# A change to a kernel

A Trainium2 kernel in Tile. Each change is traced through the code before it is run; then its result is given, and at the end why.

## The inputs

From the reference program:

~~~python
D_MODEL = 1024
BATCH = 1
SEQ = 1024
DEPTH = 1
D_MIX = D_MODEL
HG_WIDTH = D_MIX // 2
HG_HEADS = 4
HG_DK = HG_WIDTH // HG_HEADS
HG_DV = HG_WIDTH // HG_HEADS
HG_CHUNK = 64
POOL_WIDTH = D_MIX - HG_WIDTH
POOL_WINDOWS = (2, 4, 8, 16)
POOL_GROUPS = len(POOL_WINDOWS)
POOL_CG = POOL_WIDTH // POOL_GROUPS
IN_COLS = 4 * HG_WIDTH + POOL_WIDTH
N_EXPERTS = 64
TOP_K = 8
N_GROUP = 8
TOPK_GROUP = 4
D_EXPERT = 256
ROUTED_SCALE = 2.5
MOE_BLOCK = 128
LN_EPS = 1e-5
RMS_EPS = 1e-6
DEEPNORM_ALPHA = (2 * DEPTH) ** 0.25
DEEPNORM_BETA = (8 * DEPTH) ** -0.25
kernel_name = "hymba_hgrn2_pool_moe_deepnorm"
_first_inputs = setup_inputs
_narrow_inputs = setup_inputs
~~~

The reference program's inputs, by name, type and shape:

~~~text
x: float32 [1, 1024, 1024]
w_in: float32 [1, 1024, 2560]
hg_lb_logits: float32 [2, 512]
hg_norm_g: float32 [1, 512]
w_pool: float32 [1, 4, 128, 128]
pool_scale: float32 [1, 512]
w_out: float32 [1, 1024, 1024]
ln1_g: float32 [1, 1024]
ln1_b: float32 [1, 1024]
w_router: float32 [1, 1024, 64]
router_bias: float32 [1, 64]
w_gate: float32 [1, 64, 1024, 256]
w_up: float32 [1, 64, 1024, 256]
w_down: float32 [1, 64, 256, 1024]
ws_gate: float32 [1, 1024, 256]
ws_up: float32 [1, 1024, 256]
ws_down: float32 [1, 256, 1024]
ln2_g: float32 [1, 1024]
ln2_b: float32 [1, 1024]
~~~

## The kernel

This version passes the check below. Parts that the changes do not touch are left out, as marked.

~~~python
import itertools
import math
from contextlib import ExitStack
import concourse.bass as bass
import concourse.tile as tile
from concourse import mybir
from concourse._compat import with_exitstack
F32 = mybir.dt.float32
F32R = mybir.dt.float32r
BF16 = mybir.dt.bfloat16
I32 = mybir.dt.int32
U8 = mybir.dt.uint8
AF = mybir.ActivationFunctionType
ALU = mybir.AluOpType
P = 128
SEQ = 1024
D = 1024
NK = D // P
HEADS = 4
HALF = 512
NC4 = HALF // P
ALPHA = 2.0 ** 0.25
LN_EPS = 1e-5
RMS_EPS = 1e-6
EXPERTS = 64
FF = 256
SLOTS = 1152
DUMMY = 256
BIG = 3.0e38
CAPS = ((2, 192), (4, 176), (4, 160), (4, 152), (4, 148), (8, 144), (8, 136), (30, 128))
CAP = [cap for n, cap in CAPS for _ in range(n)]
SHARED_BY = (2, 2, 2, 4, 4, 4, 8, 8)
REST = [(c, m, P // n) for c, n in enumerate(SHARED_BY) for m in range(n)]
N_REST = len(REST)
WIDE = 152
MAX_BLOCKS = -(-(SEQ - CAP[-1]) // P)
LAST = 4
ROUTE_AT = 2
OUT0_AT = 5
ORDER = ("0 1 2 3 u3 u2 u1 u0", "0 1 u0 u1 2 3 u3 u2")
OUT_ORDER = [0, 1, 2, 4, 5, 6, 7, 3]
POP = (1, 2, 8)
XBANKS = (("lv", "pj", "mi", "pj"), ("lv", "pj"))
AT_END = (2, 3)
SLOTS_HI, SLOTS_LO, SLOTS_RAW = (5, 0), (4, 1), (3, 6)
AHEAD = 4
# ... lines 47 to 52 stand in the diff
               ln1_g, ln1_b, w_router, router_bias, w_gate, w_up, w_down, ws_gate, ws_up, ws_down, ln2_g, ln2_b, out):
    nc = tc.nc
    PSUM = bass.MemoryType.PSUM
    SP = mybir.EngineType.SP
    x, w_in, w_out, w_pool, out = x[0], w_in[0], w_out[0], w_pool[0], out[0]
    w_router, w_gate, w_up, w_down = w_router[0], w_gate[0], w_up[0], w_down[0]
    const = ctx.enter_context(tc.tile_pool(name="const", bufs=1))
    psum = ctx.enter_context(tc.tile_pool(name="psum", bufs=1, space=PSUM))
    def bank(tag, shape=(P, 512)):
        return psum.tile([P, 512], F32, tag=tag, name=tag, bufs={"pj": 4, "lv": 2, "mi": 2}[tag])
    def split(hi, lo, src, eng=None):
        last_split[0] = nc.scalar.activation(hi, src, AF.Copy)
        (eng or nc.vector).tensor_sub(lo, src, hi.bitcast(F32))
    last_mm = [None]
    last_split = [None]
    def mm3(ps, sh, sl, mh, ml, first, last):
        nc.tensor.matmul(ps, sh, mh, start=first, stop=False)
        nc.tensor.matmul(ps, sh, ml, start=False, stop=False)
        last_mm[0] = nc.tensor.matmul(ps, sl, mh, start=False, stop=last)
    def rsqrt(pool, src, n):
        y = pool.tile([P, n], F32, tag=f"rs_y{n}", name="rs_y", bufs=2)
        t = pool.tile([P, n], F32, tag=f"rs_t{n}", name="rs_t", bufs=2)
        nc.vector.tensor_scalar(t.bitcast(I32), src.bitcast(I32), 1, None, op0=ALU.logical_shift_right)
        nc.vector.tensor_scalar(y.bitcast(I32), t.bitcast(I32), -1.0, float(0x5F3759DF), op0=ALU.mult, op1=ALU.add)
        for _ in range(3):
            nc.vector.tensor_mul(t, y, y)
            nc.vector.scalar_tensor_tensor(t, t, -0.5, src, op0=ALU.mult, op1=ALU.mult)
            nc.vector.scalar_tensor_tensor(y, t, 1.5, y, op0=ALU.add, op1=ALU.mult)
# ... lines 81 to 88 left out
    rc = ctx.enter_context(tc.tile_pool(name="rc", bufs=1))
    dram = ctx.enter_context(tc.tile_pool(name="dram", bufs=1, space=bass.MemoryType.DRAM))
    tk = ctx.enter_context(tc.tile_pool(name="tk", bufs=1))
    left = ctx.enter_context(ExitStack())
    rt = ctx.enter_context(tc.tile_pool(name="rt", bufs=1, side="right"))
    right = ctx.enter_context(ExitStack())
    b1 = right.enter_context(tc.tile_pool(name="b1", bufs=1, side="right"))
    a1 = left.enter_context(tc.tile_pool(name="a1", bufs=1))
    def t2(tag, bufs, dt=F32, shape=(P, HALF)):
        return a1.tile(list(shape), dt, tag=tag, name=tag, bufs=bufs)
    def rows_tile():
        return tk.tile([P, D], F32, tag="h", name="h", bufs=4)
    def x_parts(k, n):
        t = tk.tile([P, 2 * NK * WIDE], F32R, tag="xt", name="xt", bufs=2)
# ... lines 103 to 111 left out
    nc.gpsimd.iota(jp, pattern=[[1, P]], base=0, channel_multiplier=-1)
    nc.gpsimd.tensor_scalar(ident, jp, 0.0, None, op0=ALU.is_equal)
# ... lines 114 to 120 left out
    def setup_masks():
        tcol = t2("gs", 2, I32)
        nc.gpsimd.iota(tcol[:, :P], pattern=[[1, P]], base=0, channel_multiplier=0)
        nc.gpsimd.iota(tcol[:, P:2 * P], pattern=[[0, P]], base=0, channel_multiplier=1)
# ... lines 125 to 129 left out
        for i in range(len(masks)):
            lv = float(1 << i)
            nc.vector.scalar_tensor_tensor(f[:, 2 * P:3 * P], f[:, :P], lv, f[:, P:2 * P], op0=ALU.is_ge, op1=ALU.mult)
            nc.vector.scalar_tensor_tensor(masks[i], f[:, :P], 2 * lv, f[:, 2 * P:3 * P], op0=ALU.is_lt, op1=ALU.mult)
        nc.gpsimd.iota(inv_cnt, pattern=[[1, 16]], base=1, channel_multiplier=0, allow_small_or_imprecise_dtypes=True)
        nc.vector.reciprocal(inv_cnt, inv_cnt)
    def setup_params():
        ps = bank("mi")
        nc.tensor.transpose(ps[:, :16], stage[0:16, :P], ident[0:16, 0:16])
        raw = const.tile([P, 16], F32, name="rawpar")
        nc.vector.tensor_copy(raw, ps[:, :16])
        mx = const.tile([P, 4], F32, name="mxpar")
        ex = const.tile([P, 8], F32, name="expar")
        nc.vector.tensor_max(mx, raw[:, 0:4], raw[:, 4:8])
        nc.vector.tensor_sub(ex[:, 0:4], raw[:, 0:4], mx)
        nc.vector.tensor_sub(ex[:, 4:8], raw[:, 4:8], mx)
# ... lines 146 to 149 left out
        nc.vector.tensor_scalar(par[:, OML:OML + 4], par[:, LB:LB + 4], -1.0, 1.0, op0=ALU.mult, op1=ALU.add)
        nc.vector.tensor_scalar(par[:, GN:GN + 4], raw[:, 8:12], math.sqrt(float(P)), None, op0=ALU.mult)
        nc.vector.tensor_copy(par[:, PSC:PSC + 4], raw[:, 12:16])
    wph = a1.tile([P, 4, P], F32R, name="wph")
    wpl = a1.tile([P, 4, P], F32R, name="wpl")
    def load_piece(src, shape, eng=None):
        raw = b1.tile([P, 512], F32, tag="wraw", name="wraw", bufs=3)
        hi = b1.tile([P, 512], F32R, tag="whi", name="whi", bufs=4)
        lo = b1.tile([P, 512], F32R, tag="wlo", name="wlo", bufs=4)
        nc.sync.dma_start(raw.rearrange("p (a b) -> p a b", a=shape[0]), src)
        split(hi, lo, raw, eng)
        return [t.rearrange("p (a b) -> p a b", a=shape[0]) for t in (hi, lo)]
    def in_src(kind, h, kh):
        c = {"q": 0, "f": 512, "v": 1024, "g": 1536, "u": 2048}[kind] + h * P
        return w_in[kh * 512:(kh + 1) * 512, c:c + P].rearrange("(k p) c -> p k c", p=P), (4, P)
    def out_src(n, k):
        return w_out[k * P:(k + 1) * P, n * 512:(n + 1) * 512].rearrange("(k p) c -> p k c", p=P), (1, 512)
    def order(text):
        return [step for w in text.split() for step in ([("u", int(w[1]))] if w[0] == "u" else [(k, int(w)) for k in "fqvg"])]
# ... lines 169 to 172 left out
    for hf in range(2):
        for i, (k, h) in enumerate(kinds[hf]):
            if hf == 1 and i == OUT0_AT:
                sources += [("o", 0, n, c) for _, cols in GROUPS[0] for c in OUT_ORDER for n in cols]
            sources += [("i", k, h, kh) for kh in range(2)]
    sources += [("o", 1, n, c) for _, cols in GROUPS[1] for c in OUT_ORDER for n in cols]
    pieces = []
    taken = [0]
    def prefetch():
        n = len(pieces)
        if n < len(sources):
            src = sources[n]
            pieces.append(load_piece(*(in_src(*src[1:]) if src[0] == "i" else out_src(*src[2:])), eng=nc.gpsimd if src[0] == 'o' and src[1] and src[3] % 2 else None))
# ... lines 186 to 192 left out
    def x_transposed(hf, xts):
        xh = [a1.tile([P, 4, HALF], F32R, tag="xh", name="xh", bufs=2) for _ in range(2)]
        xl = [a1.tile([P, 4, HALF], F32R, tag="xl", name="xl", bufs=2) for _ in range(2)]
        xts = xts or [load_x(hf * NC4 + t) for t in range(NC4)]
        n = 0
        for kh, t in [(kh, t) for t in range(NC4) for kh in range(2)] if hf == 0 else [(kh, t) for kh in range(2) for t in range(NC4)]:
            ps = bank(XBANKS[hf][n % len(XBANKS[hf])]).rearrange("p (a b) -> p a b", a=4)
            for k in range(4):
                nc.tensor.transpose(ps[:, k, :], xts[t][:, (kh * 4 + k) * P:(kh * 4 + k + 1) * P], ident)
# ... lines 202 to 207 left out
        ps = bank("pj")
        for kh in range(2):
# ... lines 210 to 224 left out
        nc.scalar.activation(f, sg, AF.Identity, scale=par[:, OML + h:OML + h + 1], bias=par[:, LB + h:LB + h + 1])
        k = t2("k", 2)
        nc.scalar.activation(k, f, AF.Identity, scale=-1.0, bias=ones[:, 0:1])
# ... lines 228 to 253 left out
            nc.tensor.matmul(r["ps"][c // 2][:, c % 2, :], chunks(k)[:, c, :], q[:, c, :], start=True, stop=True)
# ... lines 255 to 260 left out
    def scores_level(i, r):
        lv = 1 << i
# ... lines 263 to 311 left out
    def mixed(slot, src_fn):
# ... lines 313 to 315 left out
        lo = b1.tile([P, HALF], F32R, tag="mxl", name="mxl", bufs=8)
# ... lines 317 to 319 left out
        ps = bank("mi")
# ... lines 321 to 336 left out
    def pool_mix(hf, g, ps):
# ... lines 338 to 346 left out
        cur, base = u, 0
# ... lines 348 to 364 left out
    lng, lnb = [rt.tile([P, D], F32, tag="yc", name=name, bufs=2) for name in ("lng", "lnb")]
    def row_bcast(dst, src, eng=nc.gpsimd):
        eng.dma_start(dst, bass.AP(tensor=src.tensor, offset=src.offset, ap=[[0, P], [1, src.shape[-1]]]))
# ... lines 368 to 389 left out
    def out_project(hf, mx, groups):
        hts = {}
        after = []
        for tiles, cols in groups:
# ... lines 394 to 398 left out
            pss = {(t, n): bank("pj") for t in tiles for n in cols}
            for i, k in enumerate(OUT_ORDER):
                hi, lo = mx[k]
# ... lines 402 to 455 left out
    def drop(n):
        for i in range(min(n, len(drops))):
            with tc.issue_after(last_mm[0].ins):
                sc = drops.pop(0)()
            if i == 0:
                tc.add_manual_dep(sc.ins, last_mm[0].ins.name, mybir.DependencyInfo(mybir.DependencyClass.Sync, mybir.DependencyReason.DATA), reason="a few at a time")
# ... lines 462 to 479 left out
    slots = rt.tile([P, SEQ // P, 8], I32, name="slots")
# ... lines 481 to 489 left out
        nc.gpsimd.iota(g, pattern=[[1, 8], [-1, 8]], base=0, channel_multiplier=0, allow_small_or_imprecise_dtypes=True)
        nc.vector.tensor_scalar(lower, g, 0.0, None, op0=ALU.is_gt)
        nc.vector.tensor_add(stacked, ident[:, :EXPERTS], ident[:, EXPERTS:])
        nc.gpsimd.iota(ebase, pattern=[[SLOTS, EXPERTS]], base=1, channel_multiplier=0, allow_small_or_imprecise_dtypes=True)
        nc.gpsimd.iota(iota_e, pattern=[[1, EXPERTS]], base=0, channel_multiplier=0, allow_small_or_imprecise_dtypes=True)
# ... lines 495 to 505 left out
    def rtile(tag, shape, dt=F32):
# ... lines 507 to 512 left out
        return rt.tile([P, 2] + shape, dt, tag=tag, name=tag, bufs=1)
# ... lines 514 to 524 left out
        for kh in range(2):
# ... lines 526 to 574 left out
    def slots_of(t0, chosen):
# ... lines 576 to 602 left out
        base = rtile("eq", [EXPERTS])
# ... lines 604 to 609 left out
    def gates(t0, placed, t, j, out):
        code, c8, wt, _ = placed
        nc.vector.scalar_tensor_tensor(out, code[:, t, :], c8[:, t, j:j + 1], wt[:, t, :], op0=ALU.is_equal, op1=ALU.mult,
                                       accum_out=pairs[:, t0 + t, j, 1:2])
    def send(t0, placed):
        scr = rtile("wscr", [EXPERTS])
# ... lines 616 to 626 left out
    def list_up(t0, placed, ps, sels, first, last):
        code, c8, wt, pos = placed
        for t in range(2):
            for j in range(8):
                sel = sels[j % len(sels)]
                at = cp.tile([P, LISTED], F32, tag="at", name="at", bufs=2)
# ... lines 633 to 647 left out
    idx_a = rc.tile([P, EXPERTS], I32, name="idx_a")
# ... lines 649 to 722 left out
    def slot(tag, n, shape, dt, early=False):
        if not early:
            turns[tag] = turns.get(tag, -1) + 1
        pool, bufs = (wp, n[0]) if early or turns[tag] % sum(n) >= n[1] else (cp, n[1])
        return pool.tile([P, shape], dt, tag=tag, name=tag, bufs=bufs)
    sent = []
    def load_piece_of(w, j, early=False, into=None, wide=False):
        raw = into or [slot("raw", SLOTS_RAW, 1024, F32, early) for _ in range(2)]
        for q in range(2):
            if j < 2:
                src = w[q].rearrange("(p k) f -> p (k f)", k=NK)[:, j * 1024:(j + 1) * 1024]
            else:
                src = w[2].rearrange("(j p) f -> j p f" if wide else "(p j) f -> j p f", j=2)[q]
# ... lines 736 to 739 left out
    def split_halves(raw, eng=None, early=False):
# ... lines 741 to 754 left out
    xT = x_transposed(0, x_first)
# ... lines 756 to 759 left out
    def setup_later(after):
        z = rows_tile()
        first = nc.gpsimd.memset(z, 0.0)
        tc.add_manual_dep(first.ins, after.name, mybir.DependencyInfo(mybir.DependencyClass.Sync, mybir.DependencyReason.DATA), reason="the loads that the start needs come first")
# ... lines 764 to 776 left out
    def head_parts(hf, h, r):
        def lv(*idx):
# ... lines 779 to 788 left out
    for hf in range(2):
        if hf:
            xT = x_transposed(1, [])
        r = {}
        for i, (kind, h) in enumerate(kinds[hf]):
# ... lines 794 to 817 left out
            for _ in range(POP[1] if len(pend) > POP[2] else POP[0]):
                if pend:
                    pend.pop(0)()
            if kind == "g":
                pend += head_parts(hf, h, r)
    while pend:
        pend.pop(0)()
    drop(len(drops))
    left.close()
    wp = left.enter_context(tc.tile_pool(name="wp", bufs=1))
# ... lines 828 to 833 left out
    cp = right.enter_context(tc.tile_pool(name="cp", bufs=1, side="right"))
    made = rt.tile([P, D], F32, tag="yc", name="made", bufs=2)
    kept = made[:, :2 * LISTED].rearrange("p (s o) -> p s o", o=2)
# ... lines 837 to 839 left out
    nc.gpsimd.iota(seats, pattern=[[1, LISTED]], base=SEQ, channel_multiplier=0, allow_small_or_imprecise_dtypes=True)
    for q in range(2):
        read = nc.gpsimd.dma_start(kept[q * EXPERTS:(q + 1) * EXPERTS], table.rearrange("(e s) o -> e s o", s=SLOTS)[:, 0:LISTED, :])
        for sc in scatters:
            tc.add_manual_dep(read.ins, sc.ins.name, mybir.DependencyInfo(mybir.DependencyClass.Sync, mybir.DependencyReason.DATA), reason="the lists are read whole")
    listed = bank("pj")[:, :LISTED]
# ... lines 846 to 849 left out
    nc.vector.tensor_scalar(empty, cnt, float(SEQ), None, op0=ALU.add)
    nc.vector.scalar_tensor_tensor(lists[:EXPERTS], seats[:EXPERTS], empty[:EXPERTS], seats[:EXPERTS], op0=ALU.is_ge, op1=ALU.mult)
    nc.vector.tensor_add(kept[:EXPERTS, :, 0], kept[:EXPERTS, :, 0], lists[:EXPERTS])
    list_up(late[1][0], placed, listed, sels, False, True)
    for q in range(2):
        e = slice(q * EXPERTS, (q + 1) * EXPERTS)
        nc.vector.tensor_add(lists[e], listed[e], kept[e, :, q])
    rank_tables(perm)
    with tc.issue_after(placed_at[0].ins):
        count_blocks(counts)
    def gather(g, idx):
        nc.gpsimd.indirect_dma_start(out=g, out_offset=None, in_=h_ext[:, :], in_offset=bass.IndirectOffsetOnAxis(ap=idx, axis=0))
        return g
    def extra_rows():
        return cp.tile([P, D], F32, tag="xg", name="xg", bufs=3)
    def transposed(g, n, put):
        gv = g.rearrange("p (m k) -> p k m", k=NK)
        for kh in range(2):
            ps = bank("lv").rearrange("p (k t) -> p k t", k=4)[:, :, :n]
            for k in range(4):
                nc.tensor.transpose(ps[:, k, :], gv[:n, kh * 4 + k, :], ident[:n, :n])
            put(kh, ps)
    def tokens_a(g, n):
        xh, xl = split_tiles(NK, n)
        transposed(g, n, lambda kh, ps: split(xh[:, kh * 4:kh * 4 + 4], xl[:, kh * 4:kh * 4 + 4], ps))
        return xh, xl
    def tokens_c(g, n):
        xc = [rt.tile([P, NK * P], F32R, tag="xc", name="xc", bufs=2) for _ in range(2)]
        views = [x.rearrange("p (m k s t) -> p s k m t", k=NK, s=2, t=n) for x in xc]
        def put(kh, ps):
            for i, v in enumerate(views):
                split(*[v[:, s, kh * 4:kh * 4 + 4] for s in range(2)], ps[:, :, 64 * i:64 * i + 64].rearrange("p k (m t) -> p k m t", t=n))
        transposed(g, P, put)
        return [v[:, i] for v in [x.rearrange("p (m k s t) -> p m k s t", k=NK, s=2, t=n) for x in xc] for i in range(64 // n)]
    def d_w(pieces, j, n):
        return [t[:, j * D + n * 512:j * D + (n + 1) * 512] for t in pieces[2]]
    def swiglu(pg, pu, gate, n):
        sg = wp.tile([P, FF], F32, tag="sg", name="sg", bufs=2)
        nc.scalar.activation(sg[:n], pg, AF.Silu)
        h = wp.tile([P, FF], F32, tag="hh", name="hh", bufs=2)
        if gate is None:
            nc.vector.tensor_mul(h[:n], sg[:n], pu)
        else:
            nc.vector.scalar_tensor_tensor(h[:n], sg[:n], gate[:n], pu, op0=ALU.mult, op1=ALU.mult)
        return h
    def h_transposed(h, n):
        ps = bank("mi")
# ... lines 897 to 904 left out
    class UnitA:
        n = P
        pg = None
        def x(self, k):
            return [t[:, k, :] for t in self.xT]
        def y_tile(self):
            return cp.tile([P, D], F32, tag="ya", name="ya", bufs=2)
        def products(self, part):
            for k in range(NK // 2 * part, NK // 2 * (part + 1)):
                wh, wl = gu_w(self.w, k)
                mm3(self.pg[:self.n], *self.x(k), wh, wl, k == 0, k == NK - 1)
        def gate_up(self, part):
            if part == 0:
                self.pg = self.pg or bank("pj")
            self.products(part)
            if part:
                self.h = swiglu(self.pg[:self.n, :FF], self.pg[:self.n, FF:], self.gate, self.n)
        def turn(self):
            n = self.n
            ph = h_transposed(self.h, n)
            hT = [t[:, :2 * n] for t in h_tiles()]
            split(*hT, ph)
            self.hT = [t.rearrange("p (j t) -> p j t", j=2) for t in hT]
        def down(self):
            y = self.y_tile()
            for n in range(2):
                ps = bank("pj")
                for j in range(2):
                    wh, wl = d_w(self.w, j, n)
                    mm3(ps[:self.n], self.hT[0][:, j, :], self.hT[1][:, j, :], wh, wl, j == 0, j == 1)
                self.take_y(y[:self.n, n * 512:(n + 1) * 512], ps[:self.n], n)
            self.store(y)
    class Shared(UnitA):
# ... lines 938 to 940 left out
        def load(self):
            self.g = extra_rows()
            nc.sync.dma_start(self.g, h_ext[self.t * P:(self.t + 1) * P, :])
        def tokens(self):
            self.xT = tokens_a(self.g, self.n)
        def y_tile(self):
            return self.g
        def take_y(self, y, ps, n):
            nc.vector.scalar_tensor_tensor(y, self.g[:, n * 512:(n + 1) * 512], ALPHA, ps, op0=ALU.mult, op1=ALU.add)
        def store(self, y):
            nc.sync.dma_start(acc[self.t * P:(self.t + 1) * P, :], y)
    class SharedHeld(Shared):
        def load(self):
            self.g, self.held = h_parts[self.t]
            self.pg = ahead.get(self.t)
        def products(self, part):
            if self.t not in ahead:
                super().products(part)
        def tokens(self):
            pass
        def x(self, k):
            return self.held[k]
        def gate_up(self, part):
# ... lines 964 to 975 stand in the diff
            self.n = min(CAP[r], P)
        def load(self):
            self.g = rows_tile()
            gather(self.g[:self.n], idx_a[:self.n, self.r:self.r + 1])
        def tokens(self):
            self.xT = tokens_a(self.g, self.n)
            self.gate = gate_a[:self.n, self.r:self.r + 1]
        def take_y(self, y, ps, n):
# ... lines 984 to 989 stand in the diff
            self.c, self.m, self.n = REST[r]
            self.lead = lead if self.m else self
        def load(self):
            if self.m == 0:
                self.g = gather(extra_rows(), idx_c[:, self.c:self.c + 1])
        def tokens(self):
            if self.m == 0:
                self.xc = tokens_c(self.g, self.n)
            self.xT = self.lead.xc[self.m]
            self.gate = gate_s[:, self.r:self.r + 1]
        def gate_up(self, part):
            n = self.n
            if part == 0:
                self.pg = bank("pj")
            pg = self.pg
            for k in range(NK // 2 * part, NK // 2 * (part + 1)):
                wh, wl = gu_w(self.w, k)
                x = self.xT[:, k].rearrange("p s t -> p (s t)")
                nc.tensor.matmul(pg[:2 * n], x, wh, start=k == 0, stop=False)
                nc.tensor.matmul(pg[:2 * n], x, wl, start=False, stop=k == NK - 1)
            if part == 0:
                return
            f = rt.tile([64, D], F32, tag="yc", name="fold", bufs=2)[:, :2 * FF]
            nc.scalar.activation(f[:n], pg[n:2 * n], AF.Copy)
            nc.vector.tensor_add(f[:n], f[:n], pg[0:n])
            self.h = swiglu(f[:n, :FF], f[:n, FF:], self.gate, n)
        def turn(self):
            n = self.n
            ph = h_transposed(self.h, n).rearrange("p (j t) -> p j t", j=2)
            self.hT = h_tile("hTh")[:, :4 * n].rearrange("p (j s t) -> p j s t", j=2, s=2)
            split(self.hT[:, :, 0], self.hT[:, :, 1], ph)
        def down(self):
            n, cut = self.n, CAP[self.r] - P
            y = rt.tile([64, D], F32, tag="yc", name="yc", bufs=2)
            for half in range(2):
                ps = bank("pj")
                for j in range(2):
                    h = self.hT[:, j].rearrange("p s t -> p (s t)")
                    for i, w in enumerate(d_w(self.w, j, half)):
                        nc.tensor.matmul(ps[:2 * n], h, w, start=j + i == 0, stop=j + i == 2)
                yn = y[:n, half * 512:(half + 1) * 512]
                nc.scalar.activation(yn, ps[n:2 * n], AF.Copy)
                nc.vector.tensor_add(yn, yn, ps[0:n])
            s = scatter_add(y[:cut], idx_s[:cut, self.r:self.r + 1])
            tc.declare_no_dep(s.ins, self.routed.sent.ins, reason="one expert's tokens are distinct")
    class Wide:
# ... lines 1036 to 1040 left out
        def load(self):
            self.g = gather(rows_tile(), idx_a[:, self.r:self.r + 1])
            if self.m == 0:
                self.gx = gather(extra_rows(), idx_c[:, self.c:self.c + 1])
        def tokens(self):
            xt = x_parts(NK, self.n)
            transposed(self.g, P, lambda kh, ps: split(xt[:, kh * 4:kh * 4 + 4, 0, :P], xt[:, kh * 4:kh * 4 + 4, 1, :P], ps))
# ... lines 1048 to 1051 left out
        def gate_up(self, part):
            n = self.n
            if part == 0:
                self.hT = h_tiles()
            ps = [bank("pj") for _ in range(2)]
            for k in range(NK):
                x = self.xt[:, k].rearrange("p s t -> p (s t)")
                for q in range(2):
                    wh, wl = [t.rearrange("p (q k f) -> p q k f", q=2, k=NK)[:, q, k] for t in self.w[part]]
                    products = [(wh, 2 * n), (wl, n)][::-1 if k == NK - 1 else 1]
                    for i, (w, cols) in enumerate(products):
                        nc.tensor.matmul(ps[q][:, :cols], w, x[:, :cols], start=k + i == 0, stop=k + i == NK)
            g, u = [wp.tile([P, FF], F32, tag=t, name=t, bufs=2)[:, :n] for t in ("sg", "hh")]
            for t, p in zip((g, u), ps):
                nc.scalar.activation(t, p[:, n:2 * n], AF.Copy)
                nc.vector.tensor_add(t, t, p[:, :n])
            nc.scalar.activation(g, g, AF.Silu)
            nc.vector.tensor_mul(u, u, g)
            hT = self.hT[part]
            nc.gpsimd.memset(hT[:, n:P + 32].bitcast(F32), 0.0)
            split(hT[:, :P], hT[:, P + 64:], u[:, :P])
            split(hT[:, P:n], hT[:, P + 32:n + 32], u[:, P:], nc.gpsimd)
        def turn(self):
            pass
        def down(self):
            r, n, cut = self.r, self.n, self.n - P
            y = cp.tile([P, D], F32, tag="ya", name="ya", bufs=2)
            rest = rt.tile([64, D], F32, tag="yc", name="yc", bufs=2)
            for half in range(2):
                ps = bank("pj")
                for j in range(2):
                    mm3(ps, self.hT[j][:, :P], self.hT[j][:, P + 64:], *d_w(self.w, j, half), j == 0, j == 1)
                nc.scalar.activation(y[:, half * 512:(half + 1) * 512], ps, AF.Copy, scale=gate_a[:, r:r + 1])
            sent = scatter_add(y, idx_a[:, r:r + 1])
            for half in range(2):
                ps = bank("pj")
                for j in range(2):
                    h = self.hT[j][:, P:n + 32]
                    for i, w in enumerate(d_w(self.w, j, half)):
                        nc.tensor.matmul(ps[:cut + 32], h, w, start=j + i == 0, stop=j + i == 2)
                yn = rest[:cut, half * 512:(half + 1) * 512]
                nc.scalar.activation(yn, ps[32:32 + cut], AF.Copy)
                nc.vector.tensor_add(yn, yn, ps[:cut])
            nc.gpsimd.tensor_scalar(rest[:cut], rest[:cut], gate_s[:cut, r:r + 1], None, op0=ALU.mult)
            s = scatter_add(rest[:cut], idx_s[:cut, r:r + 1])
            tc.declare_no_dep(s.ins, sent.ins, reason="one expert's tokens are distinct")
    def scatter_add(y, idx):
        return nc.gpsimd.indirect_dma_start(out=acc[:, :], out_offset=bass.IndirectOffsetOnAxis(ap=idx, axis=0),
                                            in_=y, in_offset=None, compute_op=ALU.add)
    singles = list(range(N_REST, EXPERTS))
    order_r = []
    for r in range(N_REST):
        order_r.append(r)
        while len(singles) > LAST and (len(singles) - LAST) * N_REST > (EXPERTS - N_REST - LAST) * (N_REST - 1 - r):
            order_r.append(singles.pop(0))
    order_r += singles
    def routed_weights(r):
        e = nc.values_load(ids_i[0:1, r:r + 1], engines=[SP], min_val=0, max_val=EXPERTS - 1, skip_runtime_bounds_check_because=IN_RANGE)
        return [w[bass.ds(e, 1)].rearrange("o a b -> (o a) b") for w in (w_gate, w_up, w_down)]
    spare = [lambda: [cp.tile([P, D], F32, tag="ya", name="ya", bufs=2) for _ in range(2)]]
    def piece_loads():
        for r in order_r + [None]:
            w = w_shared if r is None else routed_weights(r)
            for j in range(3):
                yield load_piece_of(w, j, into=spare.pop(0)() if spare else None, wide=is_wide(r))
# ... lines 1117 to 1120 left out
    weights = [[] for _ in range(EXPERTS + 1)]
    def half_splits():
        for r, w in zip(order_r + [None], weights):
            for j in range(3):
                if j < 2 and is_wide(r):
                    if j == 0:
                        raw = [loaded.pop(0) for _ in range(2)]
                    halves, n = split_columns(raw, j), 2 * j
                else:
                    halves, n = split_halves(loaded.pop(0)), 1
                for q, parts in enumerate(halves):
                    if q:
                        w.append(parts)
                        load_pieces(n)
                    yield
    steps = half_splits()
    def split_ahead(n):
        for _ in range(n):
            next(steps, None)
    held = [SharedHeld(t, shared) for t in range(NC4, SEQ // P)]
    units = [Shared(t, shared) for t in range(NC4) if t not in AT_END]
    n_shared = len(units)
    lead = None
    for r in order_r:
        if is_wide(r):
# ... lines 1146 to 1152 stand in the diff
            lead = units[-1].lead
    n_loaded = [0]
    def load_to(n):
        while n_loaded[0] < min(n, len(units)):
            units[n_loaded[0]].load()
            n_loaded[0] += 1
    load_to(2)
    for unit, before in zip(held + [None] * 2, [None] * 2 + held):
        if unit:
            unit.load()
            unit.gate_up(0)
            unit.gate_up(1)
        if before:
            before.turn()
            before.down()
    units[0].tokens()
    used = iter(weights)
    def step(u, unit):
        if isinstance(unit, (Routed, Wide)):
            unit.w = next(used)
        elif u >= n_shared:
            unit.w = units[u - 1].w
        if u < n_shared:
            n = 2 * (u + 2 == n_shared)
        else:
            n = 2 if isinstance(unit, Wide) or isinstance(unit, Routed) and unit.r >= N_REST else 1
        unit.gate_up(0)
        if isinstance(unit, (Shared, Rest, Wide)) or unit.r >= N_REST:
            split_ahead(n)
        if u:
            units[u - 1].turn()
        load_to(u + 3)
        if u + 1 < len(units):
            units[u + 1].tokens()
        split_ahead(n if isinstance(unit, (Shared, Rest)) else 2)
        unit.gate_up(1)
        if u:
            units[u - 1].down()
        split_ahead(n)
# ... lines 1192 to 1199 stand in the diff
    ln2 = slot("hi", SLOTS_HI, 2048, F32)
    lng2, lnb2 = ln2[:, :D], ln2[:, D:]
    row_bcast(lng2, ln2_g[0], nc.sync)
    row_bcast(lnb2, ln2_b[0], nc.sync)
    last = [SharedLast(t, shared) for t in AT_END]
    for unit in last:
        unit.load()
    units[-1].turn()
    last[0].tokens()
    units[-1].down()
# ... lines 1210 to 1227 stand in the diff
        xT = xc[0].rearrange("p (k t) -> p k t", k=NK)
        gv = g.rearrange("p (m k) -> p k m", k=NK)
        for kh in range(2):
            ps = bank("lv")
            for k in range(4):
                nc.tensor.transpose(ps[:, k * P:(k + 1) * P], gv[:, kh * 4 + k, :], ident)
            nc.scalar.activation(xT[:, kh * 4:kh * 4 + 4, :].rearrange("p k t -> p (k t)"), ps, AF.Copy)
# ... lines 1235 to 1241 stand in the diff
        nc.scalar.activation(hT.rearrange("p j t -> p (j t)"), ph, AF.Copy)
        y = cp.tile([P, D], F32, tag="ya", name="ya", bufs=2)
# ... lines 1244 to 1250 stand in the diff
        return nc.values_load(t, engines=engines, min_val=lo, max_val=hi, skip_runtime_bounds_check_because=IN_RANGE)
    def fill_table():
        pad = slot("raw", SLOTS_RAW, 1024, F32, True)[:EXPERTS, :2 * DUMMY].rearrange("p (s o) -> p s o", o=2)
        nc.gpsimd.memset(pad, 0)
        nc.gpsimd.iota(pad[:, :, 0], pattern=[[1, DUMMY]], base=SEQ, channel_multiplier=0, allow_small_or_imprecise_dtypes=True)
        tv = table.rearrange("(e s) o -> e s o", s=SLOTS)
        for c in range(0, SLOTS, DUMMY):
            n = min(DUMMY, SLOTS - c)
            nc.gpsimd.dma_start(tv[:, c:c + n, :], pad[:, :n, :])
        scatters.clear()
        for t in range(SEQ // P):
            for j in range(8):
                to_table(t, j)
    worst = load_i(nblk_i[0:1, EXPERTS:EXPERTS + 1], 0, MAX_BLOCKS, mybir.ALL_ENGINES)
    with tc.If(worst > 0):
        fill_table()
        with tc.For_i(0, EXPERTS) as r:
            blocks_r = load_i(nblk_i[0:1, bass.ds(r, 1)], 0, MAX_BLOCKS, mybir.ALL_ENGINES)
            e_sp = load_i(ids_i[0:1, bass.ds(r, 1)], 0, EXPERTS - 1, [SP])
            cap_sp = load_i(caps_i[0:1, bass.ds(r, 1)], CAP[-1], CAP[0], [SP])
# ... lines 1271 to 1313 stand in the diff
    import numpy as np
    import concourse.bacc as bacc
    from concourse.bass_utils import run_bass_kernel_spmd
    nc = bacc.Bacc("TRN2", target_bir_lowering=False, num_devices=1)
    arrays, args = {}, []
    for name in _INS:
        a = np.ascontiguousarray(inputs[name])
        arrays[f"in_{name}_dram"] = a
        args.append(nc.dram_tensor(f"in_{name}_dram", a.shape, mybir.dt.from_np(a.dtype), kind="ExternalInput").ap())
    args.append(nc.dram_tensor("out_0_dram", (1, SEQ, D), F32, kind="ExternalOutput").ap())
    with tile.TileContext(nc) as tc:
        tile_layer(tc, *args)
    r = run_bass_kernel_spmd(nc, [arrays], core_ids=[0])
    return r.results[0]["out_0_dram"]
~~~

## The check

Each version is built for the chip and then run in the instruction-level simulator with its race detector on. The run must end, and the outputs must be finite and agree with the reference within bounds. A version can fail by a data race, a semaphore race, a deadlock, NaN or inf, wrong values, a read of memory that it has not written, or a refusal by the build. The simulator fills memory that was never written with NaN and refuses most reads of bytes that still belong to an earlier tile. Tile gives a tile its slot at its first write; tiles of one tag take their slots in the order in which the code first writes them, while other ready work may be reordered; a deadlock over slots is found when the kernel is built. The race detector takes semaphore waits and drains, with what follows from them, as order. Queue order serves between TensorE's matmuls and transposes, except in the row-tile case below; on another engine it does not order a compute instruction's write after an earlier compute instruction's read, whatever the distance. It also counts as data races, when nothing orders them, two engines on one PSUM bank and 32-partition quadrant, reads included; two matmuls from different row tiles of one tiling mode into one bank and quadrant; and two Pool instructions in which different Q7 cores both read or both write the same 16 partitions, the cores being counted from each operand's start partition. A wait on an engine's compute instruction covers its earlier compute instructions. Most reads of SBUF or PSUM bytes last written under another tensor's name are refused, padding included.

## Change 1, to the kernel above

~~~diff
--- before.py
+++ after.py
@@ -47,6 +47,8 @@
 CALM = 6
 BEHIND = 3
 LISTED = 192
+KEPT = 2
+ON_ALL = (0, 4, 6, 2)
 IN_RANGE = "ids, counts and blocks are worked out on the chip within these bounds for any scores"
 @with_exitstack
 def tile_layer(ctx: ExitStack, tc: tile.TileContext, x, w_in, hg_lb_logits, hg_norm_g, w_pool, pool_scale, w_out,
@@ -964,12 +966,9 @@
             with tc.issue_after(scored[0].ins):
                 super().gate_up(part)
     class SharedLast(Shared):
-        def y_tile(self):
-            return sums[self.t]
-        def take_y(self, y, ps, n):
-            nc.vector.tensor_add(y, y, ps)
-        def store(self, y):
-            pass
+        def add_to(self, ps, half):
+            for j in range(2):
+                mm3(ps, self.hT[0][:, j, :], self.hT[1][:, j, :], *d_w(self.w, j, half), False, j == 1)
     class Routed(UnitA):
         def __init__(self, r):
             self.r = r
@@ -984,6 +983,19 @@
             nc.scalar.activation(y, ps, AF.Copy)
         def store(self, y):
             self.sent = scatter_add(y[:self.n], idx_a[:self.n, self.r:self.r + 1])
+    class RoutedKept(Routed):
+        def mark(self, columns):
+            at = rt.tile([P, 4], F32, tag="sm", name="sm", bufs=8)
+            nc.vector.tensor_copy(at[:, 0:1], idx_a[:, self.r:self.r + 1])
+            self.hot = rt.tile([P, D], F32R, tag="yc", name="hot", bufs=2)
+            nc.vector.tensor_scalar(self.hot, columns, at[:, 0:1], None, op0=ALU.is_equal)
+        def y_tile(self):
+            self.y = [tk.tile([P, D], F32R, tag="h", name="h", bufs=4) for _ in range(2)]
+            return self.y[0]
+        def take_y(self, y, ps, n):
+            split(*[t[:, n * 512:(n + 1) * 512] for t in self.y], ps)
+        def store(self, y):
+            pass
     class Rest:
         def __init__(self, r, lead, routed):
             self.r, self.routed = r, routed
@@ -1146,7 +1158,7 @@
             units.append(Wide(r, lead))
             lead = units[-1].lead
             continue
-        a = Routed(r)
+        a = (RoutedKept if r >= EXPERTS - KEPT else Routed)(r)
         units.append(a)
         if r < N_REST:
             units.append(Rest(r, lead, a))
@@ -1192,8 +1204,14 @@
     load_pieces(AHEAD)
     for u in range(n_shared):
         step(u, units[u])
+    kept = units[-KEPT:]
     with tc.manual_schedule(engines={mybir.EngineType.PE}):
         for u in range(n_shared, len(units)):
+            if u == len(units) - 1:
+                columns = extra_rows()
+                nc.gpsimd.iota(columns, pattern=[[1, SEQ]], base=0, channel_multiplier=0, allow_small_or_imprecise_dtypes=True)
+                for unit in kept:
+                    unit.mark(columns)
             step(u, units[u])
     split_ahead(6)
     shared = weights[-1]
@@ -1210,18 +1228,22 @@
     last[0].gate_up(0)
     last[1].tokens()
     last[0].gate_up(1)
-    last[1].gate_up(0)
+    nc.gpsimd.tensor_scalar(lng2, lng2, math.sqrt(D), None, op0=ALU.mult)
     def overflow_block(e_sp, start):
         pair = rt.tile([P, 2], F32, name="o_pair")
         ix = rt.tile([P, 1], I32, name="o_ix")
         tv = table.rearrange("(e s) o -> e s o", s=SLOTS)
         nc.sync.dma_start(pair, tv[bass.ds(e_sp, 1), bass.ds(start, P), :].rearrange("o p c -> p (o c)"))
         nc.vector.tensor_copy(ix, pair[:, 0:1])
-        wg = [slot("lo", SLOTS_LO, 2048, F32, True).rearrange("p (k f) -> p k f", k=NK) for _ in range(2)]
-        wd = slot("lo", SLOTS_LO, 2048, F32, True).rearrange("p (j d) -> p j d", j=2)
+        wg = [[slot("raw", SLOTS_RAW, 1024, F32).rearrange("p (k f) -> p k f", k=4) for _ in range(2)] for _ in range(2)]
+        wd = [slot("raw", SLOTS_RAW, 1024, F32) for _ in range(2)]
         for m, w in enumerate((w_gate, w_up)):
-            nc.sync.dma_start(wg[m], w[bass.ds(e_sp, 1)].rearrange("o (p k) f -> p (o k) f", k=NK))
-        nc.sync.dma_start(wd, w_down[bass.ds(e_sp, 1)].rearrange("o (p j) d -> p (o j) d", j=2))
+            src = w[bass.ds(e_sp, 1)].rearrange("o (p k) f -> p (o k) f", k=NK)
+            for kh in range(2):
+                nc.sync.dma_start(wg[m][kh], src[:, kh * 4:kh * 4 + 4])
+        src = w_down[bass.ds(e_sp, 1)].rearrange("o (p j) d -> p (o j) d", j=2)
+        for j in range(2):
+            nc.sync.dma_start(wd[j], src[:, j])
         g = gather(extra_rows(), ix[:, 0:1])
         gate = pair[:, 1:2]
         xc = [rt.tile([P, NK * P], F32, tag="xc", name="xc", bufs=2) for _ in range(2)]
@@ -1235,7 +1257,7 @@
         pg = bank("pj")
         for m in range(2):
             for k in range(NK):
-                nc.tensor.matmul(pg[:, m * FF:(m + 1) * FF], xT[:, k, :], wg[m][:, k, :], start=k == 0, stop=k == NK - 1)
+                nc.tensor.matmul(pg[:, m * FF:(m + 1) * FF], xT[:, k, :], wg[m][k // 4][:, k % 4, :], start=k == 0, stop=k == NK - 1)
         h = swiglu(pg[:, :FF], pg[:, FF:], gate, P)
         ph = h_transposed(h, P)
         hT = xc[1][:, :2 * P].rearrange("p (j t) -> p j t", j=2)
@@ -1244,7 +1266,7 @@
         for n in range(2):
             py = bank("pj")
             for j in range(2):
-                nc.tensor.matmul(py, hT[:, j, :], wd[:, j, n * 512:(n + 1) * 512], start=j == 0, stop=j == 1)
+                nc.tensor.matmul(py, hT[:, j, :], wd[j][:, n * 512:(n + 1) * 512], start=j == 0, stop=j == 1)
             nc.vector.tensor_copy(y[:, n * 512:(n + 1) * 512], py)
         scatter_add(y, ix[:, 0:1])
     def load_i(t, lo, hi, engines):
@@ -1271,43 +1293,58 @@
             with tc.For_i(0, blocks_r) as b:
                 start = nc.s_assert_within(cap_sp + b * P, CAP[-1], SLOTS - P, skip_runtime_bounds_check_because=IN_RANGE)
                 overflow_block(e_sp, start)
-    squared = [None]
-    sums = {}
+    sums, sms = {}, {}
     def load_sum(t):
         sums[t] = slot("raw", SLOTS_RAW, 1024, F32)
         nc.sync.dma_start(sums[t], acc[t * P:(t + 1) * P, :])
-    def finish(t):
-        y = sums[t]
-        sm = rt.tile([P, 4], F32, tag="sm", name="sm", bufs=8)
+    def products(t, tag, more=None):
+        ps = [bank(tag) for _ in range(2)]
+        for half in range(2):
+            moves = [(unit.hot, y) for unit in kept for y in unit.y]
+            for i, (hot, y) in enumerate(moves):
+                nc.tensor.matmul(ps[half], hot[:, t * P:(t + 1) * P], y[:, half * 512:(half + 1) * 512],
+                                 start=i == 0, stop=more is None and i + 1 == len(moves))
+            if more:
+                more.add_to(ps[half], half)
+        return ps
+    def add(t, ps):
+        sms[t] = rt.tile([P, 4], F32, tag="sm", name="sm", bufs=8)
+        for half in range(2):
+            y = sums[t][:, half * 512:(half + 1) * 512]
+            nc.vector.scalar_tensor_tensor(y, ps[half], 1.0, y, op0=ALU.mult, op1=ALU.add, accum_out=sms[t][:, half:half + 1])
+        nc.vector.tensor_scalar(sms[t][:, 2:3], sms[t][:, 0:1], sms[t][:, 1:2], -1.0 / D, op0=ALU.add, op1=ALU.mult)
+    def spread(t):
+        sm = sms[t]
         scr = cp.tile([P, D], F32, tag="ya", name="ya", bufs=2)
-        nc.scalar.activation(scr, y, AF.Copy, scale=1.0 / D, accum_out=sm[:, 0:1])
-        nc.gpsimd.tensor_scalar(sm[:, 2:3], sm[:, 0:1], -1.0, None, op0=ALU.mult)
-        squared[0] = nc.scalar.activation(scr, y, AF.Square, bias=sm[:, 2:3], accum_out=sm[:, 1:2])
-        nc.gpsimd.tensor_scalar(sm[:, 1:2], sm[:, 1:2], 1.0 / D, LN_EPS, op0=ALU.mult, op1=ALU.add)
+        nc.scalar.activation(scr, sums[t], AF.Square, bias=sm[:, 2:3], accum_out=sm[:, 1:2])
+        nc.vector.tensor_scalar(sm[:, 1:2], sm[:, 1:2], D * LN_EPS, None, op0=ALU.add)
         nc.gpsimd.tensor_tensor(sm[:, 3:4], sm[:, 1:2], mhalf, op=ALU.pow)
-        nc.vector.scalar_tensor_tensor(y, y, sm[:, 0:1], lng2, op0=ALU.subtract, op1=ALU.mult)
-        nc.vector.scalar_tensor_tensor(y, y, sm[:, 3:4], lnb2, op0=ALU.mult, op1=ALU.add)
+    def scale(t):
+        y, sm = sums[t], sms[t]
+        nc.vector.scalar_tensor_tensor(y, y, sm[:, 2:3], lng2, op0=ALU.add, op1=ALU.mult)
+        if t in ON_ALL:
+            nc.scalar.activation(y, y, AF.Copy, scale=sm[:, 3:4])
+            nc.gpsimd.tensor_add(y, y, lnb2)
+        else:
+            nc.vector.scalar_tensor_tensor(y, y, sm[:, 3:4], lnb2, op0=ALU.mult, op1=ALU.add)
         nc.sync.dma_start(out[t * P:(t + 1) * P, :], y)
-    for t in range(SEQ // P):
+    ends = [0, 1, 4, 5, 6, 7, *AT_END]
+    for t in ends:
         load_sum(t)
-    finish(0)
-    with tc.issue_after(squared[0].ins):
-        last[1].gate_up(1)
-    finish(1)
-    with tc.issue_after(squared[0].ins):
-        last[0].turn()
-    finish(4)
-    finish(5)
-    with tc.issue_after(squared[0].ins):
-        last[0].down()
-    with tc.issue_after(squared[0].ins):
-        last[1].turn()
-    finish(2)
-    with tc.issue_after(squared[0].ins):
-        last[1].down()
-    finish(6)
-    finish(7)
-    finish(3)
+    fill = [lambda: last[1].gate_up(0), lambda: last[1].gate_up(1), last[0].turn, last[1].turn]
+    before = None
+    with tc.manual_schedule(engines={mybir.EngineType.PE}):
+        for i, t in enumerate(ends):
+            more = last[AT_END.index(t)] if t in AT_END else None
+            add(t, products(t, "pj" if more else ("lv", "mi")[i % 2], more))
+            if fill:
+                fill.pop(0)()
+            if before is not None:
+                spread(before)
+                scale(before)
+            before = t
+        spread(before)
+        scale(before)
 _INS = ["x", "w_in", "hg_lb_logits", "hg_norm_g", "w_pool", "pool_scale", "w_out", "ln1_g", "ln1_b", "w_router", "router_bias",
         "w_gate", "w_up", "w_down", "ws_gate", "ws_up", "ws_down", "ln2_g", "ln2_b"]
 def kernel(**inputs):
~~~

### Trace

1. The hunks in order.
 - New constants `KEPT = 2` and `ON_ALL`.
 - `SharedLast` loses `y_tile`, `take_y` and `store`, and gains `add_to`.
 - New `RoutedKept`: tags `sm`, `yc` and `h`; it reads `idx_a`; it has no scatter.
 - `a = (RoutedKept if r >= EXPERTS - KEPT ...)`.
 - `kept = units[-KEPT:]`, an iota into tag `xg`, and two `mark` calls before the last step.
 - `last[1].gate_up(0)` is moved, and `lng2` is scaled on Pool.
 - `overflow_block` takes six `raw` slots instead of three early `lo` ones.
 - The tail is rewritten as `products`, `add`, `spread`, `scale`, with banks `lv`, `mi`, `pj` and PE order fixed.

2. Which units are kept? `SHARED_BY` sums to 34, so `N_REST` is 34. `singles` is 34..63, and the last four follow every Rest. Hence `units[-2:]` are 62 and 63, exactly those with r >= 62. Their `CAP` is 128, so n = 128 and neither has a Rest that would read `self.routed.sent`. `kept` was earlier the list view of `made`; every printed use of that view precedes the rebinding, and no printed closure holds it.

3. `mark`: `nc.vector.tensor_copy(at[:, 0:1], idx_a[...])` turns int32 ids into fp32, exact below 2^24. `columns` holds 0..1023 in each partition. `hot[p, c]` is 1 where c is the token of seat p. Empty seats carry ids from SEQ up (`base=SEQ` for `seats`), so they match no column and give a zero row. A pointer scalar in fp32 against an fp32 stream is legal. The output is F32R, holding only 0 and 1.

4. Slots for `mark`. `xg` has 3 buffers: `columns`, then `last[0].g`, `last[1].g`, then the overflow gather, which can take the slot of `columns` once both marks have read it. `yc` has 2, and both become `hot`; the last earlier users are Rest and Wide, whose `down` precedes this step because four singles follow them. No later printed line takes `yc`. `sm` has 8: two `at` and then eight `sms`. The seventh and eighth of these need the two `at` slots, whose readers are the marks, done long before.

5. Tag `h`, 4 buffers. Unit 63's `g` is loaded before and transposed in step len-2. Then come y62 hi and lo in the last step, and y63 hi and lo in `units[-1].down()`. The four y tiles take all four slots, and the last of them needs `g63` to be free. Its transposes come earlier in PE order. The overflow block takes no `h`, so the tiles live to the tail without a cycle.

6. Are the kept values right? `down` calls `take_y(y[:128, ...], ps[:128], n)`, which runs `split` of both halves of `self.y`. The gate was already applied in `swiglu`. Both column halves are written before `products` reads them. The product has `hot[:, t*P:(t+1)*P]` as stationary, K = 128 seats, M = 128 tokens, and y as moving, N = 512. That yields each token's row: what `scatter_add` would have added to `acc`. Blocks past the cap still go by `overflow_block`, so nothing is counted twice.

7. Accumulation flags. For t = 0 there are four moves: start on the first, stop on the fourth. For t = 2 and 3, `more` continues through `mm3(..., False, j == 1)`: six more products, stop at the last. Each half has its own bank, and no other `start=True` falls into it meanwhile. This meets the Trainium skill's PSUM rule that the first matmul of a group clears the bits and the others do not.

8. Overflow weights. `src` is [128, 8, 256]; `src[:, kh*4:kh*4+4]` is [128, 4, 256] and fits a 1024-column `raw` tile. `wg[m][k // 4][:, k % 4, :]` covers k = 0, 3, 4, 7 as (0,0), (0,3), (1,0), (1,3): right. `wd[j]` is [128, 1024]. Six tiles are taken by turn from 6 + 3 slots; any nine consecutive turns use six of `cp` and three of `wp`. The early `pad` takes one `wp` slot and is read by DMAs that can finish. The eight `sums` follow and also fit within one window of nine.

9. Could the tail run out of `hT` tiles? Both turns now precede both `add_to` calls, so two sets are live. `h_tiles` is left out, so its buffer count is not seen. The printed code already needs as much: a Wide unit writes `hT[0]` in `gate_up(0)` before the preceding single's `turn`, and `hT[1]` before that single's `down` reads its pair. Four tiles are live there on a fixed PE order, so the suspicion does not lead to a deadlock.

10. Banks in the fixed PE order.
 - i = 0: `lv` twice, then `gate_up(0)` takes one `pj`.
 - i = 1: `mi` twice, then `gate_up(1)` and `swiglu`, which frees that `pj`.
 - i = 2: `lv` again after `add(0)`'s reads, then `last[0].turn` takes one `mi` after an `add` of t = 1.
 - i = 3: `mi` twice, waiting for the split of that `ph`, then `last[1].turn` after `add(5)`.
 - i = 6 and 7: two `pj` each, four in all, with none held.

 Every wait points at Vector or Scalar work that depends only on earlier PE instructions. As for `hh`, 2 buffers: `last[0].h` stays live, the overflow's is released, and `last[1].h` takes that one. Even on the other slot it would wait only for transposes that need no `last[1].h`.

11. The normalisation. `add` writes `y = ps * 1.0 + y` with accumulated halves, one PSUM input only, as the skill's PSUM page allows. Passing `gates` relies on `accum_out` being a sum over a masked row. Column 2 is (s0 + s1) * (-1/D), minus the mean. `spread` gives D*var, adds D*eps, and the power with `mhalf` (its fill is in left-out lines; the old use fixes it as -0.5) gives rstd/sqrt(D). `lng2` was multiplied by sqrt(D) once, outside any loop, after its DMA. The product is right. In `scale`, the old subtraction of the mean becomes addition of its negative. The `ON_ALL` branch multiplies by `sm[:, 3:4]` and adds `lnb2`: the same result.

12. Tiles 2 and 3. The old code added the shared result to `sums[t]` without ALPHA; the new one adds the same `ps` along with the kept rows. `load_sum` covers all eight in `ends`, once each. `last[AT_END.index(t)]` maps 2 to `last[0]` and 3 to `last[1]`, and both `turn` calls are popped at i = 2 and 3.

13. Pool neighbours: the `lng2` scaling, `pow` and `tensor_add(y, y, lnb2)` all start at partition 0, so each core keeps to its own 16 partitions. None has a PSUM operand. Cross-engine order on `y` and `sm` comes from Tile's tracking, since all are pool tiles with named views.

14. Weighing. No fault has been found. The riskiest new access is the read of `hot` and `self.y` across the overflow loop, in tags `yc` and `h`; it is closed by `overflow_block` taking in SBUF only `raw`, `xg`, `xc`, `sg`, `hh`, `ya` and its own small tiles. What remains is the left-out `h_tiles` and the builder's treatment of the second `manual_schedule`. The forecast is that this version should pass.

Verdict before the run: it passes the check (chance of passing: 82 in 100).

### Result

The version passed the check. It also gave the right result on a Trainium2 chip.

## Why change 1 passed

A near version deadlocked:

~~~text
DeadlockException: Deadlock detected!
Tile lo_15336 (needed by I-15094, BassTileConditionalBlock from kernel.py::1282) is waiting for a slot of tag 'lo' (without tag= or offset=, a tile's tag is its name) of pool 'wp' (bufs=4); only 3 of that tag's slots are held (by lo_14932, lo_14945, lo_14987), but this control-flow block can't start until as many are free as its body uses.
If the tiles on a line above must be live at the same time, raise bufs= for their tag or give some of them another tag.
  line 1356, in kernel: with tile.TileContext(nc) as tc:
~~~

From that version to this one (the hunks that bear on the fault; 4 others are left out):

~~~diff
--- before.py
+++ after.py
@@ -1235,9 +1236,13 @@
         nc.sync.dma_start(pair, tv[bass.ds(e_sp, 1), bass.ds(start, P), :].rearrange("o p c -> p (o c)"))
         nc.vector.tensor_copy(ix, pair[:, 0:1])
-        wg = [slot("lo", SLOTS_LO, 2048, F32, True).rearrange("p (k f) -> p k f", k=NK) for _ in range(2)]
-        wd = slot("lo", SLOTS_LO, 2048, F32, True).rearrange("p (j d) -> p j d", j=2)
+        wg = [[slot("raw", SLOTS_RAW, 1024, F32).rearrange("p (k f) -> p k f", k=4) for _ in range(2)] for _ in range(2)]
+        wd = [slot("raw", SLOTS_RAW, 1024, F32) for _ in range(2)]
         for m, w in enumerate((w_gate, w_up)):
-            nc.sync.dma_start(wg[m], w[bass.ds(e_sp, 1)].rearrange("o (p k) f -> p (o k) f", k=NK))
-        nc.sync.dma_start(wd, w_down[bass.ds(e_sp, 1)].rearrange("o (p j) d -> p (o j) d", j=2))
+            src = w[bass.ds(e_sp, 1)].rearrange("o (p k) f -> p (o k) f", k=NK)
+            for kh in range(2):
+                nc.sync.dma_start(wg[m][kh], src[:, kh * 4:kh * 4 + 4])
+        src = w_down[bass.ds(e_sp, 1)].rearrange("o (p j) d -> p (o j) d", j=2)
+        for j in range(2):
+            nc.sync.dma_start(wd[j], src[:, j])
         g = gather(extra_rows(), ix[:, 0:1])
         gate = pair[:, 1:2]
~~~

The place most likely to break was slot supply at the overflow block. `last[1].gate_up(0)`, `gate_up(1)` and both `add_to` calls now stand after it, under `manual_schedule` on PE, so the shared weights' `lo` tiles are still wanted when the block starts.

The near version drew three `lo` tiles in the block, all early and so from `wp`: `SLOTS_LO` is (4, 1), four buffers. The message shows three held, likely the shared gate, up and down parts, leaving one free. Its rule decides the case: the block "can't start until as many are free as its body uses".

The holders are likely released only by PE work kept behind the block. The third product pair takes `lv` again, needing `add(0)`, whose `sums[0]` is read from `acc` after the block's scatters, so the `add_to` calls, which read the down part, cannot run before the block. Both `gate_up` calls stand before that pair and do not need `sums`. That their parts were held too is likely the order within tag `pj`: `gate_up(0)` takes a new `pj` tile, and the code first writes it after those of the block. That would be a cycle.

This version takes six `raw` tiles by turn from `SLOTS_RAW` (3, 6). Their weights are split by then, and the `sums` tiles come later.

The base kernel kept three `lo` draws safely. Its tail left PE free, and `issue_after(squared[0].ins)` binds only ScalarE instructions. The gate and up products could likely finish first, leaving one `lo` tile held and three free.

The trace in hindsight. The forecast was right, but the risk that the near version met was never examined. Step 8 came closest: its count of six `raw` tiles over nine slots holds, yet it says nothing of why `lo` would fail.

Step 10 is false in "Every wait points at Vector or Scalar work that depends only on earlier PE instructions". `add(0)` also reads `sums[0]`, loaded by `load_sum` from `acc` after the overflow block, so the third pair of products waits on the block.

Step 14 called the `hot` and `self.y` reads riskiest; the contested slots were those of `lo`. The pass settles the doubt in steps 9 and 14 over `h_tiles`, and that over the second `manual_schedule`, for this version. Step 9 rested on left-out lines, as did step 11 for `mhalf`.

To carry over. When a change moves uses of tiles behind a Tile control-flow block or fixes an engine's order there, count for each tag the body draws the slots still held at its start against `bufs`, since, as the message puts it, the block "can't start until as many are free as its body uses".
